# A change to a kernel

A Trainium2 kernel in raw Bass. Each change is traced through the code before it is run; then its result is given, and at the end why.

## The inputs

From the reference program:

~~~python
D_MODEL = 1024
BATCH = 1
SEQ = 1024
DEPTH = 1
N_META = 16
SSD_HEAD_DIM = 64
SSD_INNER = D_MODEL
SSD_HEADS = SSD_INNER // SSD_HEAD_DIM
SSD_GROUPS = 2
SSD_STATE = 128
SSD_CONV = 4
CHUNK = 128
SB_HEAD_DIM = 64
SB_WIDTH = D_MODEL
SB_HEADS = SB_WIDTH // SB_HEAD_DIM
Q_BLOCK = 128
MIX_WIDTH = SSD_INNER + SB_WIDTH
D_FF = 256 * ((8 * D_MODEL // 3 + 255) // 256)
FFN_CONV = 3
EPS = 1e-6
XBC_WIDTH = SSD_INNER + 2 * SSD_GROUPS * SSD_STATE
OFF_Z = 0
OFF_XBC = OFF_Z + SSD_INNER
OFF_DT = OFF_XBC + XBC_WIDTH
OFF_Q = OFF_DT + SSD_HEADS
OFF_K = OFF_Q + SB_WIDTH
OFF_V = OFF_K + SB_WIDTH
IN_COLS = OFF_V + SB_WIDTH
D_MIX = D_MODEL
NORM_EPS = 1e-6
GLA_HEADS = 4
GLA_DK = 64
GLA_DV = 128
GLA_KW = GLA_HEADS * GLA_DK
GLA_VW = GLA_HEADS * GLA_DV
GLA_GATE_RANK = 16
GLA_TAU = 16.0
GLA_CHUNK = 64
RWKV_HEAD = 64
RWKV_W = D_MIX - GLA_VW
RWKV_HEADS = RWKV_W // RWKV_HEAD
RWKV_DECAY_RANK = 64
RWKV_A_RANK = 64
RWKV_GN_EPS = 64e-5
GLA_IN = sum(GLA_SPLITS)
def setup_inputs(seed=0):
    out = dict(first_inputs(seed))
    for name, value in second_inputs(seed + 1).items():
        if name != "x":
            out[name + "_2"] = value
    return out
def setup_inputs(seed=0):
    import zlib
    import numpy as np
    out = dict(_drawn_inputs(seed))
    spreads = {}
    factors = {'ssd_conv_b': 5.757,
     'ffn_conv_b': 8.0,
     'gla_gate_bias_2': 5.15,
     'gla_norm_w_2': 4.399,
     'rwkv_w_up_2': 5.16,
     'rwkv_a0_2': 6.796,
     'rwkv_k_k_2': 15.944,
     'rwkv_k_a_2': 3.761,
     'rwkv_ln_w_2': 4.801,
     'rwkv_ln_b_2': 22.3}
    for name, (base, spread) in spreads.items():
        noise = np.random.default_rng([zlib.crc32(name.encode()), seed]).standard_normal(out[name].shape)
        drawn = base * np.exp(spread * noise) if base else spread * noise
        out[name] = __import__('jax').numpy.asarray(drawn.astype(out[name].dtype))
    for name, factor in factors.items():
        out[name] = (out[name] * factor).astype(out[name].dtype)
    return out
~~~

## The kernel

This version passes the check below. Parts that the changes do not touch are left out, as marked.

~~~python
from contextlib import ExitStack
import math
import concourse.bass as bass
from concourse import mybir
F32 = mybir.dt.float32
F16 = mybir.dt.float16
BF16 = mybir.dt.bfloat16
U32 = mybir.dt.uint32
ALU = mybir.AluOpType
ACT = mybir.ActivationFunctionType
P = 128
D = 1024
DB = D // P
SEQ, META = 1024, 16
T = META + SEQ
BANK = 512
NT = 3
TB = 348
TW = NT * TB
NCH = 9
TP = NCH * P
HD = 64
HEADS = 16
PAIRS = HEADS // 2
XBC_B = 12
CONV = 4
# ... lines 27 to 32 left out
_COLS = {}
# ... lines 34 to 45 left out
class Phase(ExitStack):
# ... lines 47 to 51 left out
    def semaphore(self, name):
        self.used.append(self.nc.alloc_semaphore(name=name))
        return self.used[-1]
    def clear(self):
        for sem in Phase.cleared:
            self.nc.release_semaphore(sem)
        for sem in self.used:
            self.nc.gpsimd.sem_clear(sem)
        Phase.cleared[:] = self.used
class Chain:
    def __init__(self, eng, sem, base=0, alone=None):
        self.eng, self.sem, self.base, self.n, self.alone = eng, sem, base, 0, alone
    def __call__(self, ins):
# ... lines 65 to 68 left out
        else:
            self.eng.wait_ge(self.sem, self.base + self.n)
def lone_wait(S, pool, sem, value):
    pool.wait_ge(sem, value)
    pool.sem_inc(S.waited, 1)
def col(S, name, i=0, n=1):
    at, _ = _COLS[name]
    return S.cols[:, at + i:at + i + n]
def dcol(S, name, b, per=1, j=0):
    at, _ = _COLS[name]
# ... lines 79 to 81 left out
def linear_buffers(nc, ctx, w, first, kb, tag, side="left", parts=1, raw=None, like=None):
# ... lines 83 to 92 left out
    L.step = ctx.semaphore(f"w_cut_step_{tag}")
# ... lines 94 to 113 left out
def cut_first(nc, S, pool, L, slots=SLOTS):
    for s in range(L.slots_cut, slots):
        step = Chain(pool, L.step, 2 * s)
# ... lines 117 to 121 left out
def cut_weights(nc, S, pool, L, nb):
    cut_first(nc, S, pool, L)
    def one(i, s):
        step = Chain(pool, L.step, i * (2 * SLOTS) + 2 * s, alone=S)
# ... lines 126 to 135 left out
def products(nc, pe, L, xs, banks, first, nb, nt=NT, tb=TB, t0=0, after=None, ready=None):
    if first == 0:
        nc.tensor.sem_inc(L.products, SLOTS)
    def one(i, s, await_input=False):
        pe.wait_ge(L.emptied, i * SLOTS + (s + 1))
        for part in range(L.parts):
            w = s if L.parts == 1 else part
            pe.wait_ge(L.cut, (i * SLOTS + s) * L.parts + (part + 1))
# ... lines 144 to 181 left out
def norm_cut(nc, ctx, tag, src, g, kb, width, hi, lo, side="right"):
# ... lines 183 to 185 left out
    N.ysd, N.used, N.cut, N.cut_v = (ctx.semaphore(f"{n}_{tag}") for n in ("ys", "y_high", "y_cut", "y_cut_v"))
# ... lines 187 to 222 left out
def norm_phase(nc, S, tag, src, g, kb, width, out, nt=NT, tb=TB, ahead=None, sync=None, extra=None, load=None, then=None):
    kind = out[0]
    with Phase(nc) as ctx:
# ... lines 226 to 229 left out
        sem = lambda n: ctx.semaphore(f"{n}_{tag}")
        squared, odd, paired, summed, log, root, ysd, added, added_v = (sem(n) for n in (
            "squared", "odd_squared", "paired", "summed", "log", "root", "ysd", "added", "added_v"))
        landed = [sem(f"x_landed{k}") for k in range(kb)] if load else []
        padded = sem("x_padded")
        then_squared, then_summed, then_log = (sem(n) for n in ("then_squared", "then_summed", "then_log"))
# ... lines 236 to 241 left out
        ps = S.ps[:, 0:nt, 0:tb]
# ... lines 243 to 343 left out
def constants_phase(nc, S, A):
    with Phase(nc) as ctx:
        sem = lambda n: ctx.semaphore(n)
        loaded, filled = sem("params_loaded"), sem("masks_filled")
# ... lines 348 to 381 left out
def xbc_phase(nc, S, L, N, ahead):
    with Phase(nc) as ctx:
        raw = ctx.enter_context(nc.sbuf_tensor("xbc_raw", [P, SLOTS, CONV - 1 + TW], F32))
        acc = ctx.enter_context(nc.sbuf_tensor("xbc_acc", [P, SLOTS, TW], F32))
        sem = lambda n: ctx.semaphore(n)
        N.y = [raw[:, s, CONV - 1:] for s in range(SLOTS)] + [acc[:, s, :] for s in range(SLOTS)]
        zeroed, copied, conv, conv_step, silu = (sem(n) for n in ("conv_zeroed", "raw_copied", "conv_done", "conv_step", "silu_done"))
        with nc.Block() as block:
# ... lines 390 to 403 left out
            def _(act):
                nc.scalar.sem_inc(L.emptied, SLOTS)
# ... lines 406 to 408 left out
                with act.Fori(0, XBC_B // SLOTS) as i:
                    for s in range(SLOTS):
                        act.wait_ge(L.products, done(L, i * SLOTS + s))
                        act.wait_ge(conv, i * SLOTS + (s + 1))
                        nc.scalar.activation(fm(raw[:, s, CONV - 1:]), psum_tn(S, s)[:, :, 0:TB], ACT.Copy,
                                             scale=1.0 / WSCALE).then_inc(copied, 1)
                        act.wait_ge(copied, i * SLOTS + (s + 1))
                        nc.scalar.sem_inc(L.emptied, 1)
# ... lines 417 to 420 left out
            def _(dve):
                cut_by_vector(nc, S, dve, N)
                nc.vector.memset(raw[:, :, 0:CONV - 1], 0.0).then_inc(zeroed, 1)
                nc.vector.sem_inc(conv, SLOTS)
                nc.vector.sem_inc(silu, SLOTS)
                with dve.Fori(0, XBC_B // SLOTS) as i:
                    for s in range(SLOTS):
                        b = i * SLOTS + s
                        step = Chain(dve, conv_step, b * (CONV - 1))
                        dve.wait_ge(copied, i * SLOTS + (s + 1))
# ... lines 431 to 444 left out
Z_AHEAD = 2 * NT
Z_STEP = [3, 3] + [2] * 6 + [0]
Z_GATE = {0: 3, 3: 5, 5: 6, 7: DB}
def z_plan():
    at, fill, done_ = Z_AHEAD, [], []
# ... lines 450 to 454 left out
Z_FILL, Z_DONE = z_plan()
# ... lines 456 to 459 left out
def ssd_phase(nc, S, L, Lq):
    QUADS, QH = 4, 4
    with Phase(nc) as ctx:
        sb = lambda n, shape: ctx.enter_context(nc.sbuf_tensor(n, shape, F32))
        sem = lambda n: ctx.semaphore(n)
# ... lines 465 to 477 left out
        (s_low, s_act, s_dt, s_scan, s_cum, s_dat, s_tok, s_zero, s_lin, s_out, s_silu, s_cb, s_xt, s_off, s_diag, s_st,
         s_ea, s_tot, s_seg, s_exp, s_dec, s_gap, s_bt, s_cbm, s_m, s_xdt, s_t, s_y, s_decd, s_state, s_xdec) = (sem("ssd_" + n) for n in (
            "low", "act", "dt", "scan", "cum", "dat", "tok", "zero", "lin", "out", "silu", "cb", "xt", "off", "diag", "st",
            "ea", "tot", "seg", "exp", "dec", "gap", "bt", "cbm", "m", "xdt", "t", "y", "decd", "state", "xdec"))
        s_row = [[sem(f"ssd_row{i}{g}") for g in range(2)] for i in range(2)]
        ps = S.ps
# ... lines 484 to 487 left out
        at = lambda c: slice(c * P, (c + 1) * P)
        with nc.Block() as block:
            @block.sync
            def _(sp):
                def rows(c, g):
                    if c >= 2:
                        sp.wait_ge(s_diag, 2 * (c - 2) + g + 1)
                    sp.dma_start(seg2[:, c % 2, 8 * g:8 * g + 8, :], cum_d[8 * g:8 * g + 8, at(c)].partition_broadcast(P)).then_inc(s_row[c % 2][g], 16)
# ... lines 496 to 500 left out
                sp.wait_ge(s_scan, NCH)
# ... lines 502 to 517 left out
            def _(pool):
                def cut(b):
# ... lines 520 to 522 left out
                    nc.gpsimd.tensor_scalar(raw, raw, WSCALE, 1.0, ALU.mult, ALU.mult).then_inc(L.step, 1)
                    pool.wait_ge(L.step, 2 * b + 1)
                    pool.wait_ge(s_lin, NT * (b - SLOTS + 1))
                    nc.gpsimd.tensor_scalar(hi, raw, 1.0, 1.0, ALU.mult, ALU.mult).then_inc(L.step, 1)
                    pool.wait_ge(L.step, 2 * b + 2)
# ... lines 528 to 546 left out
                for s in range(SLOTS):
                    pool.wait_ge(s_lin, NT * (DB - SLOTS + s + 1))
                    cut_first(nc, S, pool, Lq, s + 1)
            @block.tensor
            def _(pe):
                def linear(g):
                    b, n = g // NT, g % NT
                    pe.wait_ge(L.cut, b + 1)
                    if g >= 2:
                        pe.wait_ge(s_out, g - 1)
# ... lines 557 to 562 left out
                    last.then_inc(s_lin, 1)
# ... lines 564 to 610 left out
                pe.wait_ge(s_scan, NCH)
# ... lines 612 to 641 left out
            def _(act):
                def place(g):
                    b, n = g // NT, g % NT
                    act.wait_ge(s_lin, g + 1)
                    nc.scalar.activation(S.z[:, b, n * TB:(n + 1) * TB], lin_ps(g), ACT.Copy, scale=1.0 / WSCALE).then_inc(s_out, 1)
                def gates(b0, b1):
                    if b0 == b1:
                        return
                    act.wait_ge(s_out, NT * b1)
# ... lines 651 to 666 left out
                def begin(c):
# ... lines 668 to 672 left out
                    rows = seg2[:, s, :, :].rearrange("p (b a) n -> p b a n", a=2)
                    for a in range(2):
                        nc.scalar.activation(ea2[a * HD:(a + 1) * HD, s, :, :], rows[a * HD:(a + 1) * HD, :, a, :], ACT.Exp).then_inc(s_ea, 1)
# ... lines 676 to 705 left out
                for c in range(NCH):
                    fill, more = Z_FILL[c], c + 1 < NCH
                    if more:
# ... lines 709 to 712 left out
                    if more:
# ... lines 714 to 718 left out
                    if more:
# ... lines 720 to 725 left out
                    if more:
# ... lines 727 to 734 left out
            def _(dve):
# ... lines 736 to 765 left out
                def output(c, g):
# ... lines 767 to 769 left out
                    nc.vector.tensor_tensor(S.xbc[:, mine, at(c)], yt[:, mine, :], diag_ps.rearrange("p (a n) -> p a n", a=4), ALU.add).then_inc(s_y, 1)
# ... lines 771 to 794 left out
                for c in range(NCH):
                    x = S.dt[:, 1, at(c)]
                    nc.vector.tensor_tensor_scan(x, x, x, 0.0, ALU.add, ALU.min).then_inc(s_scan, 1)
# ... lines 798 to 810 left out
                for c in range(NCH):
                    more = c + 1 < NCH
# ... lines 813 to 816 left out
                    if more:
# ... lines 818 to 822 left out
                    if more:
# ... lines 824 to 836 left out
QKV_B = 3 * PAIRS
NSTEP = 9
STEPS = PAIRS * NSTEP
LAG = 2
GROUPS = 3 * NT
class Step:
    def __init__(self, n):
        self.n, self.p, self.j = n, n // NSTEP, n % NSTEP
        self.rows = P if self.j else META
        self.keys = META + P * self.j
        self.wide = min(self.keys, SEQ)
        self.q0 = META + P * (self.j - 1) if self.j else 0
        self.k0 = SEQ - P * self.j
        self.slot = self.j % 3
    def cuts(self):
        return [(at, min(at + BANK, self.wide)) for at in range(0, self.wide, BANK)]
# ... lines 853 to 855 left out
ATT = [Step(n) for n in range(STEPS)]
def turns():
    out, count = {}, {"all": 0, "full": 0, "meta": 0, "pv": 0}
    for s in range(STEPS + LAG):
        mine = []
        if s < STEPS and ATT[s].j == 1:
            mine += [("v", ATT[s].p, i) for i in range(3)]
        if s >= LAG:
            mine += [("w", s - LAG, i) for i in range(1 + len(ATT[s - LAG].full()))]
        out[s] = []
        for kind, of, i in mine:
            r = Names()
            r.kind, r.of, r.i, r.at = kind, of, i, count["all"]
            count["all"] += 1
            if kind == "w":
                form = "full" if i else "meta"
                r.slot, r.form = count[form], form
                count[form] += 1
                r.pv = count["pv"]
                count["pv"] += 1
            out[s].append(r)
    return out
TURNS = turns()
LAST_TURN = {n: TURNS[n + LAG][-1].at for n in range(STEPS)}
# ... lines 880 to 885 stand in the diff
        sem = lambda n: ctx.semaphore(f"att_{n}")
        sb = lambda n, shape, dt=F32: ctx.enter_context(nc.sbuf_tensor(f"att_{n}", shape, dt))
        q, k, v = sb("q", [P, 2, T]), sb("k", [P, 2, T]), sb("v", [P, T + META])
        vt, vm = sb("v_tokens", [P, 2, NSTEP - 1, P]), sb("v_meta", [2 * META, 2, P])
        beta = [sb(f"beta{i}", [P, 2, min(META + P * (6 + i), SEQ)]) for i in range(3)]
        keep = sb("keep", [P, 2, SEQ])
        mq = sb("meta_weights", [P, 3, 2, META])
        beta_more, keep_more = sb("beta_more", [P, 2, META]), sb("keep_more", [P, 2, META])
# ... lines 894 to 901 stand in the diff
        ytile = lambda n: slice(n * TB, (n + 1) * TB)
        flat = S.ps[:, :, :].rearrange("p a n -> p (a n)")
# ... lines 904 to 910 stand in the diff
            @block.sync
            def _(sp):
                for b in range(SLOTS, QKV_B):
                    sp.wait_ge(L.cut, b - SLOTS + 1)
                    sp.dma_start(L.raw[:, b % SLOTS, :], L.w[L.first + b]).then_inc(L.landed[b % SLOTS], 16)
                for s in range(SLOTS):
                    sp.wait_ge(L.cut, QKV_B - SLOTS + s + 1)
                    sp.dma_start(Lo.raw[:, s, :], Lo.w[2 * s]).then_inc(Lo.landed[s], 16)
            @block.gpsimd
            def _(pool):
                def cut(b, part):
                    w = b % SLOTS
                    raw, hi, lo = L.raw[:, w, :], L.hi[:, w, :], L.lo[:, w, :]
                    if part == 0:
                        pool.wait_ge(L.landed[w], 16 * (b // SLOTS + 1))
                        nc.gpsimd.tensor_scalar(raw, raw, WSCALE, 1.0, ALU.mult, ALU.mult).then_inc(L.step, 1)
                    elif part == 1:
                        pool.wait_ge(L.step, 2 * b + 1)
                        pool.wait_ge(s_lin, NT * (b - SLOTS + 1))
                        nc.gpsimd.tensor_scalar(hi, raw, 1.0, 1.0, ALU.mult, ALU.mult).then_inc(L.step, 1)
                    else:
                        pool.wait_ge(L.step, 2 * b + 2)
# ... lines 933 to 946 stand in the diff
                for part in range(3):
                    cut(3, part)
                cut(4, 0)
                for n in range(STEPS + 1):
                    if n >= 1:
                        for a in range(2):
                            weights(n - 1, a)
                    if n < STEPS:
                        b, part = 3 * ATT[n].p + 4 + (ATT[n].j + 1) // 3, (ATT[n].j + 1) % 3
                        if b < QKV_B:
                            cut(b, part)
                    if n < STEPS and ATT[n].p == PAIRS - 1 and ATT[n].j in (1, 2):
                        s = ATT[n].j - 1
                        pool.wait_ge(s_lin, NT * (QKV_B - SLOTS + s + 1))
                        cut_first(nc, S, pool, Lo, s + 1)
            @block.tensor
            def _(pe):
                def linear(g, k0, k1):
                    b, n = g // NT, g % NT
                    if k0 == 0:
                        pe.wait_ge(L.cut, b + 1)
                        if g >= 2:
                            pe.wait_ge(s_out, g - 1)
# ... lines 970 to 975 left out
                    if k0 < k1 == DB:
                        last.then_inc(s_lin, 1)
                def scores(n):
                    t = ATT[n]
                    if t.j == 0:
                        pe.wait_ge(s_out, GROUPS * t.p + 2 * NT)
                    pe.wait_ge(s_keep, 2 * n)
                    qs = [q[half(a), t.p % 2, t.q0:t.q0 + t.rows] for a in range(2)]
                    ks = [k[half(a), t.p % 2, t.k0:T] for a in range(2)]
                    for lo_, hi_ in t.cuts():
                        for a in range(2):
                            last = nc.tensor.matmul(z_ps(a)[0:t.rows, lo_:hi_], qs[a], ks[a][:, lo_:hi_], start=True, stop=(lo_ > 0))
                    for a in range(2):
                        last = nc.tensor.matmul(z_ps(a)[0:t.rows, 0:t.rows], S.one16[0:t.rows, 0:t.rows], S.never16[0:t.rows, P - t.rows:P],
                                                start=False, stop=True)
                    if t.j == 3:
                        for a in range(2):
# ... lines 993 to 999 stand in the diff
                            pe.wait_ge(s_out, GROUPS * (r.of + 1))
                        for m in range(4 * r.i, min(4 * r.i + 4, NSTEP)):
                            if m == NSTEP - 1:
                                last = nc.tensor.transpose(turn_ps[0:2 * META, 0:P], v[:, m * P:T + META], S.ident[:, :])
                            else:
                                last = nc.tensor.transpose(turn_ps[:, (m % 4) * P:(m % 4 + 1) * P], v[:, m * P:(m + 1) * P], S.ident[:, :])
                    else:
# ... lines 1007 to 1016 stand in the diff
                def values(r):
                    t = ATT[r.of]
                    pe.wait_ge(s_copied, r.at + 1)
                    if r.i == 0:
                        if r.of:
                            pe.wait_ge(s_o, r.of)
                        last = nc.tensor.matmul(o_ps(r.of), vm[:, t.p % 2, :], wm[:, r.slot % 2, 0:t.rows],
                                                start=True, stop=(t.j == 0), skip_group_check=True)
                    else:
                        for i, (a, m) in enumerate(t.full()[r.i - 1]):
                            last = nc.tensor.matmul(o_ps(r.of)[half(a)], vt[:, t.p % 2, NSTEP - 1 - t.j + m, half(a)], wt[:, r.slot % WT, i, :],
                                                    start=False, stop=(m == t.j - 1), skip_group_check=True)
                    last.then_inc(s_pv, 1)
                for g in range(GROUPS):
                    linear(g, 0, DB)
                    if g == NT - 1:
                        pe.wait_ge(s_yacc, DB - 1)
# ... lines 1034 to 1042 stand in the diff
                        if g < QKV_B * NT:
                            linear(g, DB * i // len(rounds), DB * (i + 1) // len(rounds))
                        if i and rounds[i - 1].kind == "w":
                            values(rounds[i - 1])
                    if rounds and rounds[-1].kind == "w":
# ... lines 1048 to 1053 stand in the diff
                    b, n = g // NT, g % NT
                    p, kind = b // 3, b % 3
                    w = min(TB, T - n * TB)
                    act.wait_ge(s_lin, g + 1)
                    if kind == 0:
                        if p >= 2:
                            act.wait_ge(s_z, NSTEP * (p - 1))
                        out = q[:, p % 2, n * TB:n * TB + w]
                    else:
                        if kind == 2 and p >= 1:
                            act.wait_ge(s_turn, V_TURN[p - 1] + 1)
                        x = k[:, p % 2, :] if kind == 1 else v[:, :]
                        first, end = T - 1 - n * TB, T - 1 - n * TB - w
                        out = x[:, first:end:-1] if end >= 0 else x[:, first::-1]
                        if kind == 2 and n == 0:
                            nc.scalar.activation(v[:, T + META - 1:T - 1:-1], lin_ps(g)[:, 0:META], ACT.Copy, scale=1.0 / WSCALE)
                    nc.scalar.activation(out, lin_ps(g)[:, 0:w], ACT.Copy, scale=1.0 / WSCALE).then_inc(s_out, 1)
                def odds(n, i):
                    t, a = ATT[n], i // 2
                    u = 2 * n + a
                    if i == 0:
                        act.wait_ge(s_z, n + 1)
                        if n >= 3:
                            act.wait_ge(s_turn, LAST_TURN[n - 3] + 1)
                    out, scale, done_ = ((beta[t.slot], 0.125, s_beta), (keep, -0.125, s_keep))[i % 2]
                    if i % 2 and u >= 2:
# ... lines 1080 to 1091 stand in the diff
                            act.wait_ge(s_pv, LAST_PV[NSTEP * (r.of - 1) - 1] + 1)
                        if r.i == 2:
                            nc.scalar.activation(vm[:, r.of % 2, half(0)], turn_ps[0:2 * META, half(0)], ACT.Copy, scale=S.of_head[0:2 * META, 0:1])
                            nc.scalar.activation(vm[:, r.of % 2, half(1)], turn_ps[0:2 * META, half(1)], ACT.Copy,
                                                 scale=S.of_head[0:2 * META, 1:2]).then_inc(s_copied, 1)
                            return
                        out, of = vt[:, r.of % 2, 4 * r.i:4 * r.i + 4, :], turn_ps.rearrange("p (a n) -> p a n", n=P)
                    elif r.form == "meta":
                        if r.slot >= 2:
                            act.wait_ge(s_pv, PV_OF["meta", r.slot - 2] + 1)
                        rows = ATT[r.of].rows
                        out, of = wm[:, r.slot % 2, 0:rows], turn_ps[0:2 * META, 0:rows]
                    else:
                        if r.slot >= WT:
                            act.wait_ge(s_pv, PV_OF["full", r.slot - WT] + 1)
                        n = len(ATT[r.of].full()[r.i - 1])
                        out, of = wt[:, r.slot % WT, 0:n, :], turn_ps[:, 0:n * P].rearrange("p (a n) -> p a n", n=P)
                    nc.scalar.activation(out, of, ACT.Copy).then_inc(s_copied, 1)
                def store(n):
                    t = ATT[n]
                    act.wait_ge(s_pv, LAST_PV[n] + 1)
                    nc.scalar.activation(S.z[:, t.p, t.q0:t.q0 + t.rows], o_ps(n), ACT.Copy).then_inc(s_o, 1)
# ... lines 1114 to 1117 left out
                    nc.scalar.activation(ysq[(i - 1) % 2] if i else yacc, S.z[:, i, 0:TW], ACT.Square).then_inc(s_ysq, 1)
                    if i in (2, 5, 7):
                        place(i // 3)
                for n in range(NT):
                    act.wait_ge(s_ysum, n + 1)
                    nc.scalar.activation(N.rs[:, ytile(n)], ysums[n], ACT.Ln, scale=1.0 / (DB * P), bias=S.eps[:, 0:1]).then_inc(s_yln, 1)
                act.wait_ge(s_yln, NT)
                nc.scalar.activation(N.rs[:, :], N.rs[:, :], ACT.Exp, scale=-0.5).then_inc(s_yroot, 1)
                nc.scalar.preload_act_table(ACT.Sigmoid)
                for j in range(DB):
                    act.wait_ge(N.ysd, j + 1)
# ... lines 1129 to 1135 stand in the diff
                            odds(s, i)
                        if i < len(rounds):
                            copy(rounds[i])
                    if s + GROUPS < QKV_B * NT:
# ... lines 1140 to 1145 stand in the diff
                    dve.wait_ge(s_ysq, k + 1)
                    if k >= 2:
                        dve.wait_ge(s_yacc, k - 1)
                    nc.vector.tensor_tensor(yacc, yacc, ysq[(k - 1) % 2], ALU.add).then_inc(s_yacc, 1)
                dve.wait_ge(s_yroot, 1)
                cut_by_vector(nc, S, dve, N)
                dve.wait_ge(N.used, N.kb)
                dve.wait_ge(N.cut_v, N.kb // 4)
                dve.wait_ge(N.cut, N.kb - N.kb // 4)
                nc.vector.memset(prod[:, :, 0:1], 1.0).then_inc(s_one, 1)
                dve.wait_ge(s_one, 1)
                def scan(n, a):
# ... lines 1158 to 1164 stand in the diff
                        nc.vector.tensor_tensor_scan(out[:, 1:t.keys], x, x, 1.0, ALU.mult, ALU.min).then_inc(s_scan, 1)
                        return
                    x, more = keep[:, a, 0:t.wide], keep_more[:, a, 0:META - 1]
                    nc.vector.tensor_tensor_scan(out[:, 1:t.wide + 1], x, x, 1.0, ALU.mult, ALU.min).then_inc(s_part, 1)
# ... lines 1169 to 1177 stand in the diff
        @block.sync
        def _(sp):
            stream_weights(sp, L, nb * L.parts)
        @block.gpsimd
        def _(pool):
            if norm:
                cut_by_pool(nc, pool, norm)
            cut_weights(nc, S, pool, L, nb * L.parts)
        @block.tensor
        def _(pe):
            products(nc, pe, L, xs, banks, 0, nb, nt, tb, t0, ready=cut_ready(norm, norm_from) if norm else None)
        if plus is None:
            @block.scalar
            def _(act):
                nc.scalar.sem_inc(L.emptied, SLOTS)
                if norm:
                    cut_by_scalar(nc, act, norm)
                for first, end, func in ((0, nb if silu is None else silu, ACT.Copy), (silu, nb, ACT.Silu)):
                    if first is None:
# ... lines 1197 to 1210 left out
        else:
            @block.vector
            def _(dve):
                nc.vector.sem_inc(L.emptied, SLOTS)
# ... lines 1215 to 1219 left out
OUT_FULL = 2
# ... lines 1221 to 1225 left out
def out_parts():
# ... lines 1227 to 1232 left out
    for i, x in enumerate(parts):
# ... lines 1234 to 1237 left out
        if not same:
            loads.append(x)
# ... lines 1240 to 1249 left out
def link(ctx, tag, w, src, add, hi, lo, post_g, pre_g, buf, r=0):
# ... lines 1251 to 1253 left out
    (C.summed, C.ln, C.root, C.made, C.added, C.sq, C.acc, C.x, C.high, C.low) = (
        ctx.semaphore(f"{n}_{tag}") for n in ("summed", "ln", "root", "made", "added", "sq", "acc", "x", "high", "low"))
# ... lines 1256 to 1292 left out
def link_sum(nc, S, pe, C, i, of=None):
    if i:
        pe.wait_ge(C.acc, (DB - 1) * (C.r + 1))
    nc.tensor.matmul(C.buf.sums(i), S.ones[:, :], C.buf.acc if of is None else of, start=True, stop=True).then_inc(C.summed, 1)
def out_phase(nc, S, A, L, Lu, N, y1, hs, acc):
    x = S.xhi, S.xlo
    with Phase(nc) as ctx:
        sem = lambda n: ctx.semaphore("o_" + n)
        sb = lambda n, shape: ctx.enter_context(nc.sbuf_tensor("out_" + n, shape, F32))
# ... lines 1302 to 1305 left out
        s_zsq, s_zacc, s_zsum, s_zln, s_zroot, s_whi, s_cut, s_pr, s_sq, s_acc, s_h = (sem(n) for n in (
            "zsq", "zacc", "zsum", "zln", "zroot", "whi", "cut", "products", "sq", "acc", "h"))
        s_landed = [sem(f"landed{i}") for i in range(RING)]
        slots = [(Lu, 0), (Lu, 1), (L, 0), (L, 1)]
        part_of = lambda kind, i: {"raw": slots[i % RING][0].raw, "hi": slots[i % RING][0].hi, "lo": slots[i % RING][0].lo}[kind][:, slots[i % RING][1], :]
# ... lines 1311 to 1323 left out
        with nc.Block() as block:
            @block.sync
            def _(sp):
                for i in range(SLOTS):
                    nc.sync.sem_inc(s_landed[i], 16)
# ... lines 1329 to 1353 left out
            def _(pe):
                def part(y):
# ... lines 1356 to 1380 left out
                for y in OUT_PARTS:
                    p, v = divmod(y.unit - OUT_FULL, OUT_PASS)
# ... lines 1383 to 1389 left out
                    part(y)
# ... lines 1391 to 1395 left out
            def _(act):
# ... lines 1397 to 1415 left out
                nc.scalar.sem_inc(s_whi, SLOTS)
# ... lines 1417 to 1465 left out
            def _(dve):
# ... lines 1467 to 1469 left out
                def more(u):
                    b, tiles = OUT_UNITS[u]
                    cols = slice(tiles[0] * TB, (tiles[-1] + 1) * TB)
                    of = sq[:, :, :].rearrange("p a n -> p (a n)") if u < OUT_FULL else sq[:, (u - OUT_FULL) % NT, :]
# ... lines 1474 to 1476 left out
                    nc.vector.tensor_tensor(acc[:, cols], acc[:, cols], of, ALU.add).then_inc(s_acc, 1)
                nc.vector.sem_inc(s_cut, SLOTS)
# ... lines 1479 to 1521 left out
FTAPS = 3
def ffn_up_phase(nc, S, L, hs, ssq):
    last = slice(2 * TB, TW)
    with Phase(nc) as ctx:
        sb = lambda n: ctx.enter_context(nc.sbuf_tensor(n, [P, TW], F32))
        sem = lambda n: ctx.semaphore("ffn_" + n)
# ... lines 1528 to 1537 left out
        s_zero, s_raw, s_step, s_conv, s_gelu, s_f, s_hi, s_lo = (sem(n) for n in ("zero", "raw", "step", "conv", "gelu", "f", "hi", "lo"))
        with nc.Block() as block:
# ... lines 1540 to 1546 left out
            def _(pe):
# ... lines 1548 to 1554 left out
                nc.tensor.sem_inc(L.products, SLOTS)
# ... lines 1556 to 1571 left out
            def _(act):
                nc.scalar.sem_inc(L.emptied, SLOTS)
# ... lines 1574 to 1582 left out
                with act.Fori(0, FFB) as i:
# ... lines 1584 to 1587 left out
                    nc.scalar.sem_inc(L.emptied, 1)
# ... lines 1589 to 1592 left out
                    nc.scalar.sem_inc(L.emptied, 1)
            @block.vector
            def _(dve):
# ... lines 1596 to 1600 left out
                with dve.Fori(0, FFB) as i:
                    step = Chain(dve, s_step, i * (FTAPS - 1))
# ... lines 1603 to 1615 left out
def ffn(nc, S, A, layer, L, hs, ssq):
    with ExitStack() as ctx:
        sb = lambda n, shape, dt: ctx.enter_context(nc.sbuf_tensor(n, shape, dt, side="right"))
        S.fhi, S.flo = sb("f_hi", [P, FFB, TW], F16), sb("f_lo", [P, FFB, TW], F16)
# ... lines 1620 to 1627 left out
SUB = 64
# ... lines 1629 to 1645 left out
def second_masks(nc, S, pool, s_set):
    step = Chain(pool, s_set)
# ... lines 1648 to 1658 left out
def second_in_phase(nc, S, A, L, N, W, D, plast):
    with Phase(nc) as ctx:
        sem = lambda n: ctx.semaphore("si_" + n)
# ... lines 1662 to 1686 left out
        (s_up, s_lin, s_out, s_w64, s_hi, s_x, s_sum, s_ab, s_bon, s_g, s_tanh, s_sg, s_a, s_sq, s_ex, s_ln, s_rs, s_exps, s_step, s_mixed, s_kk,
         s_cum, s_em, s_max, s_am, s_rkr, s_rv, s_kn, s_bn, s_fin, s_pool, s_asb, s_at, s_solve, s_inv, s_cols, s_y, s_gv, s_ga) = (sem(n) for n in (
            "up", "lin", "out", "w64", "hi", "x", "sum", "ab", "bon", "g", "tanh", "sg", "a", "sq", "ex", "ln", "rs", "exps", "step", "mixed", "kk",
            "cum", "em", "max", "am", "rkr", "rv", "kn", "bn", "fin", "pool", "asb", "at", "solve", "inv", "cols", "y", "gv", "ga"))
        s_parked = [sem(f"parked{b}") for b in range(RWKV_P)]
        s_tp, s_tok, s_gs, s_gam, s_ds, s_st, s_o, s_oc, s_gsq, s_ss, s_ssc = (sem("g" + n) for n in (
# ... lines 1693 to 1697 left out
        turn_ps = S.ps[:, 4:6, :].rearrange("p a n -> p (a n)")[:, 0:6 * P]
# ... lines 1699 to 1715 left out
        with nc.Block() as block:
            @block.sync
            def _(sp):
                sp.dma_start(up[:, :], A["decay_a_up"]).then_inc(s_up, 16)
                sp.dma_start(gate_up[:, :], A["gate_up"]).then_inc(s_up, 16)
                def park(b):
                    for kind, src, ready in ((KAP_KIND, kap, None), (BT_KIND, bt, (s_fin, b + 1)), (RT_KIND, ub(b, R_), (s_rv, 2 * b + 2)),
# ... lines 1723 to 1727 left out
                        sp.dma_start(D.units[:, :, kind, b, :].rearrange("c p t -> p c t"), src.rearrange("p (c t) -> p c t", t=P)).then_inc(s_parked[b], 16)
# ... lines 1729 to 1754 left out
            def _(pool):
# ... lines 1756 to 1765 left out
                def keys(b):
# ... lines 1767 to 1785 left out
            def _(pe):
                ready = cut_ready(N)
                def linear(i, between):
                    pe.wait_ge(L.cut, i + 1)
                    if i >= SLOTS:
                        pe.wait_ge(s_out, i - SLOTS + 1)
# ... lines 1792 to 1809 left out
                    last.then_inc(s_lin, 1)
# ... lines 1811 to 1826 left out
                def removal(b):
# ... lines 1828 to 1833 left out
                    for c in range(NUNIT):
                        for par in range(2):
                            for hh in range(2):
                                rows, cols = slice(hh * HD, (hh + 1) * HD), slice((2 * c + par) * SUB, (2 * c + par + 1) * SUB)
# ... lines 1838 to 1840 left out
                def unit_turns(c):
                    pe.wait_ge(s_gv, 9)
                    pe.wait_ge(s_out, GLA0 + GV + GLA_HEADS)
# ... lines 1844 to 1860 left out
                def unit_outputs(c):
# ... lines 1862 to 1865 left out
                    for n in range(2):
                        pe.wait_ge(s_st, 2 * c + n)
                        for h in range(GLA_HEADS):
                            at = (h // 2) * P + n * SUB
                            last = nc.tensor.matmul(o_ps[h % 2][:, at:at + SUB], gst[head(h), (2 * c + n) % 3, h // 2, :], q[head(h), h // 2, unit(c, n)],
                                                    start=False, stop=(n == 1 and h >= 2))
                    last.then_inc(s_o, 1)
# ... lines 1873 to 1882 left out
                for i in range(SECOND_B + 2):
# ... lines 1884 to 1887 left out
                    b, kind = divmod(i - R0, 3)
# ... lines 1889 to 1905 left out
                    if i == GLA0 + 2:
                        pe.wait_ge(s_out, GLA0 + GLR + 1)
# ... lines 1908 to 1921 left out
            def _(act):
                def high(i):
                    if i < SECOND_B:
                        act.wait_ge(s_w64, i)
                        if i >= SLOTS:
                            act.wait_ge(s_lin, i - SLOTS + 1)
                        nc.scalar.activation(L.hi[:, i % SLOTS, :], L.raw[:, i % SLOTS, :], ACT.Copy).then_inc(s_hi, 1)
                def empty(i):
                    act.wait_ge(s_lin, i + 1)
# ... lines 1931 to 1946 left out
                    nc.scalar.activation(fm(place(i), 2), banks(i), func, scale=1.0 / WSCALE).then_inc(s_out, 1)
# ... lines 1948 to 1974 left out
                def unit_out(c):
                    act.wait_ge(s_o, c + 1)
# ... lines 1977 to 2016 left out
            def _(dve):
                cut_by_vector(nc, S, dve, N)
                step = Chain(dve, s_step)
# ... lines 2020 to 2082 left out
                def substitute(n0, n1):
# ... lines 2084 to 2088 left out
                    for n in range(n0, n1):
                        w = HALF - 1 - n
                        part = tmp[:, 0:2 * n * w].rearrange("p (s j i) -> p s j i", s=2, j=n)
# ... lines 2092 to 2140 left out
                def unit_state(c):
                    dve.wait_ge(s_ds, c + 1)
                    for n in range(2):
                        at = 2 * c + n
# ... lines 2145 to 2160 left out
def rwkv_units_phase(nc, S, D, W, plast, L, merged, parked_h, back):
    H = RWKV_H
    with Phase(nc) as ctx:
        sb = lambda n, shape: ctx.enter_context(nc.sbuf_tensor("ru_" + n, shape, F32))
        sem = lambda n: ctx.semaphore("ru_" + n)
        part = lambda ap, at, n: ap[:, at:at + n]
# ... lines 2167 to 2186 left out
        s_mean, s_dev, s_sq, s_var, s_ln, s_rs, s_v, s_hi, s_lo, s_gl, s_grs, s_gv, s_ghi, s_glo, s_back, s_lin, s_res = (sem("f" + n) for n in (
            "mean", "dev", "sq", "var", "ln", "rs", "v", "hi", "lo", "gl", "grs", "gv", "ghi", "glo", "back", "lin", "res"))
        s_bonus = [sem(f"bonus{s}") for s in range(2)]
        FSTEPS = 3
# ... lines 2191 to 2211 left out
        with nc.Block() as block:
# ... lines 2213 to 2255 left out
            def _(pe):
# ... lines 2257 to 2278 left out
                def turned(c, b, kind):
# ... lines 2280 to 2336 left out
                def values(c):
                    s = c % 2
                    pe.wait_ge(s_gc, c + 1)
                    for k, h in kh:
                        nc.tensor.matmul(h_ps[k][half(h), state_cols(h)], tkv[sub(k), s, 0, h % RWKV_P, h // RWKV_P, :],
                                         tkv[sub(k), s, 1, h % RWKV_P, h // RWKV_P, :], start=first(h), stop=False)
                    for k, h in kh:
                        last = nc.tensor.matmul(h_ps[k][half(h), state_cols(h)], tokb[sub(k), h % RWKV_P, h // RWKV_P, :], nw[sub(k), h, 1, :],
                                                start=False, stop=False)
                    last.then_inc(s_h, 1)
                    for h in ORDER:
                        last = nc.tensor.matmul(y_ps[half(h), y_cols(h)], nw[:, h, 1, :], rb[:, s, h, :], start=False, stop=False)
                    last.then_inc(s_hy, 1)
                def recur(c, k):
# ... lines 2351 to 2359 left out
                    for h in ORDER:
                        at = (h % RWKV_P) * P + k * SUB
# ... lines 2362 to 2431 left out
            def _(dve):
# ... lines 2433 to 2452 left out
                def keys(c):
# ... lines 2454 to 2465 left out
                def result(c):
                    step = Chain(dve, s_v, FSTEPS * c)
                    yc, bc, at = y[:, c % 2, :, :], bonus[:, c % 2, :, :], slice(c * P, (c + 1) * P)
# ... lines 2469 to 2579 left out
    return nc.dram_tensor(name, shape, dt, kind="Internal").ap()
def second_layer(nc, S, A, out):
# ... lines 2582 to 2588 left out
    with Phase(nc) as ctx:
        sb = lambda e, n, shape, dt=F32, **kw: e.enter_context(nc.sbuf_tensor(n, shape, dt, **kw))
        S.same, S.incl2 = (sb(ctx, n, [P, P]) for n in ("same_chunk", "incl2"))
        S.incl, S.excl, S.eye2 = (sb(ctx, n, [P, SUB]) for n in ("incl", "excl", "eye2"))
        S.scan = sb(ctx, "scan_starts", [P, SEQ])
        plast = sb(ctx, "rwkv_last", [P, RWKV_P, NSUB])
        s_set, s_parked, s_result = (ctx.semaphore(n) for n in ("masks_set", "h_parked", "result_out"))
        S.xhi, S.xlo = (sb(ctx, n, [P, DB, SEQ], F16, side="right") for n in ("second_x_hi", "second_x_lo"))
# ... lines 2597 to 2614 left out
def persistent(nc, ctx, S):
    sb = lambda n, shape, dt=F32: ctx.enter_context(nc.sbuf_tensor(n, shape, dt))
    S.cols = sb("params", [P, NCOL])
    S.ones = sb("ones", [P, P])
    S.ident = sb("ident", [P, P])
    S.upper = sb("upper", [P, P])
    S.strict = sb("strict", [P, P])
    S.one16, S.never16 = sb("one16", [P, P], BF16), sb("never16", [P, P], BF16)
    S.eps = sb("eps", [P, 1])
    S.gn_eps = sb("gn_eps", [P, 1])
    S.of_head = sb("of_head", [P, 2])
    S.waited = ctx.enter_context(nc.semaphore("waited"))
    S.ps = ctx.enter_context(nc.psum_tensor("ps", [P, 8, BANK], F32))
def program(nc, A, out):
    with ExitStack() as ctx:
        S = Names()
# ... lines 2631 to 2633 left out
        S.z = ctx.enter_context(nc.sbuf_tensor("z", [P, DB, TP], F32))
        x_scope = ExitStack()
        S.free_x = x_scope.close
        S.xhi, S.xlo = (x_scope.enter_context(nc.sbuf_tensor(n, [P, DB, TW], F16)) for n in ("x_hi", "x_lo"))
# ... lines 2638 to 2664 left out
        S.h = S.z[:, :, 0:TW]
        S.h_flat = S.z[:, :, :].rearrange("p a n -> p (a n)")
# ... lines 2667 to 2669 left out
def lay_out(inputs):
# ... lines 2671 to 2673 left out
    def put(name, a, per=1):
        at, n = _COLS[name]
# ... lines 2676 to 2684 left out
        elif name in ("ssd_dt_bias", "ssd_a_log"):
# ... lines 2686 to 2728 left out
~~~

## The check

Each version is built for the chip and then run in the instruction-level simulator with its race detector on. The run must end, and the outputs must be finite and agree with the reference within bounds. A version can fail by a data race, a semaphore race, a deadlock, NaN or inf, wrong values, a read of memory that it has not written, or a refusal by the build. The simulator fills memory that was never written with NaN and refuses most reads of bytes that still belong to an earlier tile.

## Change 1, to the kernel above

~~~diff
--- before.py
+++ after.py
@@ -880,6 +880,13 @@
 PV_OF = {(r.form, r.slot): r.pv for s in TURNS for r in TURNS[s] if r.kind == "w"}
 LAST_PV = {n: TURNS[n + LAG][-1].pv for n in range(STEPS)}
 V_TURN = {p: max(r.at for r in TURNS[p * NSTEP + 1] if r.kind == "v") for p in range(PAIRS)}
+ALONE = STEPS - NSTEP
+ALONE_TURNS = [r for s in range(ALONE, STEPS + LAG) for r in TURNS[s]]
+FIRST_ALONE = ALONE_TURNS[0].at
+TURN_BANKS = (0, 1, 6)
+def weights_by(u):
+    p, v = divmod(u, 2 * NSTEP)
+    return 2 * (NSTEP - 1) * p + max(0, v - 1)
 def attention_phase(nc, S, L, Lo, N):
     WT = 3
     with Phase(nc) as ctx:
@@ -894,8 +901,8 @@
         prod = sb("kept", [P, 3, TW])
         wt, wm = sb("w_turned", [P, WT, 4, P]), sb("w_meta", [2 * META, 2, P])
         N.y = [prod[:, j, :] for j in range(2)]
-        (s_lin, s_out, s_z, s_beta, s_keep, s_one, s_scan, s_w, s_turn, s_copied, s_pv, s_o, s_more, s_part) = (sem(n) for n in (
-            "lin", "out", "z", "beta", "keep", "one", "scan", "w", "turn", "copied", "pv", "o", "more", "part"))
+        (s_lin, s_out, s_z, s_beta, s_keep, s_one, s_scan, s_w, s_turn, s_copied, s_pv, s_o, s_more, s_part, s_meta) = (sem(n) for n in (
+            "lin", "out", "z", "beta", "keep", "one", "scan", "w", "turn", "copied", "pv", "o", "more", "part", "meta"))
         s_ysq, s_yacc, s_ysum, s_yln, s_yroot = (sem("y" + n) for n in ("sq", "acc", "sum", "ln", "root"))
         yacc, ysq = prod[:, 2, :], [prod[:, j, :] for j in range(2)]
         ysums = [S.ps[:, 2 + n, 0:TB] for n in range(NT)]
@@ -904,7 +911,7 @@
         lin_ps = lambda g: S.ps[:, g % 2, 0:TB]
         z_ps = lambda a: flat[:, (2 + 2 * a) * BANK:(4 + 2 * a) * BANK]
         z_more = flat[:, 2 * BANK:6 * BANK].rearrange("p (a n) -> p a n", a=2)[:, :, BANK:BANK + META]
-        turn_ps = S.ps[:, 6, :]
+        turn_bank = lambda r: S.ps[:, 6 if r.at < FIRST_ALONE else TURN_BANKS[(r.at - FIRST_ALONE) % 3], :]
         half = lambda a: slice(a * HD, (a + 1) * HD)
         o_ps = lambda n: S.ps[:, 7, 0:ATT[n].rows]
         with nc.Block() as block:
@@ -933,14 +940,13 @@
                         nc.gpsimd.tensor_tensor(lo, raw, hi, ALU.subtract).then_inc(L.cut, 1)
                 def weights(n, a):
                     t, u = ATT[n], 2 * n + a
-                    x = beta[t.slot][0:t.rows, a, 0:t.wide]
+                    main = t.keys - META
+                    if not main:
+                        return
+                    x = beta[t.slot][0:t.rows, a, 0:main]
                     pool.wait_ge(s_scan, u + 1)
                     pool.wait_ge(s_beta, u + 1)
-                    main = t.keys - META
-                    m = x[:, main:t.keys] if t.keys == t.wide else beta_more[:, a, :]
-                    if main:
-                        nc.gpsimd.tensor_tensor(x[:, 0:main], x[:, 0:main], prod[0:t.rows, u % 3, 0:main], ALU.mult)
-                    nc.gpsimd.tensor_tensor(mq[0:t.rows, t.slot, a, :], m, prod[0:t.rows, u % 3, main:t.keys], ALU.mult).then_inc(s_w, 1)
+                    nc.gpsimd.tensor_tensor(x, x, prod[0:t.rows, u % 3, 0:main], ALU.mult).then_inc(s_w, 1)
                 for part in range(3):
                     cut(2, part)
                 cut_by_pool(nc, pool, N)
@@ -993,7 +999,11 @@
                             last = nc.tensor.matmul(z_more[:, a, :], q[half(a), t.p % 2, T - P:T], k[half(a), t.p % 2, SEQ:T], start=True, stop=True)
                     last.then_inc(s_z, 1)
                 def turn(r):
-                    if r.at:
+                    turn_ps = turn_bank(r)
+                    if r.at >= FIRST_ALONE:
+                        pe.wait_ge(s_out, GROUPS * PAIRS)
+                        pe.wait_ge(s_copied, r.at - 2)
+                    elif r.at:
                         pe.wait_ge(s_copied, r.at)
                     if r.kind == "v":
                         if r.i == 0:
@@ -1007,10 +1017,11 @@
                         t = ATT[r.of]
                         w = beta[t.slot]
                         if r.i == 0:
-                            pe.wait_ge(s_w, 2 * r.of + 2)
+                            pe.wait_ge(s_meta, 2 * r.of + 2)
                             last = nc.tensor.transpose(turn_ps[0:2 * META, 0:t.rows], mq[0:t.rows, t.slot, :, :].rearrange("p a n -> p (a n)"),
                                                        S.ident[0:t.rows, 0:t.rows])
                         else:
+                            pe.wait_ge(s_w, weights_by(2 * r.of + 1))
                             for i, (a, m) in enumerate(t.full()[r.i - 1]):
                                 last = nc.tensor.transpose(turn_ps[:, i * P:(i + 1) * P], w[:, a, m * P:(m + 1) * P], S.ident[:, :])
                     last.then_inc(s_turn, 1)
@@ -1034,9 +1045,8 @@
                         for n in range(NT):
                             nc.tensor.matmul(ysums[n], S.ones[:, :], yacc[:, ytile(n)], start=True, stop=True).then_inc(s_ysum, 1)
                 pe.wait_ge(s_yln, NT)
-                for s in range(STEPS + LAG):
-                    if s < STEPS:
-                        scores(s)
+                for s in range(ALONE):
+                    scores(s)
                     rounds, g = TURNS[s], s + GROUPS
                     for i, r in enumerate(rounds):
                         turn(r)
@@ -1048,6 +1058,21 @@
                         values(rounds[-1])
                     if not rounds and g < QKV_B * NT:
                         linear(g, 0, DB)
+                turned = []
+                def values_behind(n, step=None):
+                    while len(turned) > n or turned and step is not None and turned[0] not in TURNS[step]:
+                        r = turned.pop(0)
+                        if r.kind == "w":
+                            values(r)
+                for s in range(ALONE, STEPS + LAG):
+                    if s < STEPS:
+                        scores(s)
+                    for r in TURNS[s]:
+                        turn(r)
+                        turned.append(r)
+                        values_behind(2)
+                    values_behind(2, s)
+                values_behind(0)
             @block.scalar
             def _(act):
                 def place(g):
@@ -1080,12 +1105,13 @@
                         act.wait_ge(s_scan, u - 1)
                     if i == 3 and t.j == 3:
                         if t.p:
-                            act.wait_ge(s_w, 2 * (n - 3))
+                            act.wait_ge(s_meta, 2 * (n - 3))
                             act.wait_ge(s_turn, LAST_TURN[n - 4] + 1)
                         nc.scalar.activation(beta_more[:, :, :], z_more, ACT.Sigmoid, scale=0.125)
                         nc.scalar.activation(keep_more[:, :, :], z_more, ACT.Sigmoid, scale=-0.125).then_inc(s_more, 1)
                     nc.scalar.activation(out[0:t.rows, a, 0:t.wide], z_ps(a)[0:t.rows, 0:t.wide], ACT.Sigmoid, scale=scale).then_inc(done_, 1)
                 def copy(r):
+                    turn_ps = turn_bank(r)
                     act.wait_ge(s_turn, r.at + 1)
                     if r.kind == "v":
                         if r.of >= 2:
@@ -1129,7 +1155,7 @@
                     nc.scalar.activation(N.hi[:, j, 0:N.width], N.y[j % len(N.y)], ACT.Copy).then_inc(N.used, 1)
                     if NT + j < GROUPS:
                         place(NT + j)
-                for s in range(STEPS + LAG):
+                for s in range(ALONE):
                     rounds = TURNS[s]
                     for i in range(max(4, len(rounds))):
                         if s < STEPS and i < 4:
@@ -1140,6 +1166,18 @@
                         place(s + GROUPS)
                     if s >= LAG:
                         store(s - LAG)
+                for s in range(ALONE, STEPS + LAG):
+                    rounds = TURNS[s]
+                    for i in range(4):
+                        if s < STEPS:
+                            odds(s, i)
+                        if i < 2 and i < len(rounds):
+                            copy(rounds[i])
+                        if i == 1 and s > ALONE:
+                            store(s - LAG - 1)
+                    for r in rounds[2:]:
+                        copy(r)
+                store(STEPS - 1)
             @block.vector
             def _(dve):
                 for k in range(1, DB):
@@ -1158,7 +1196,8 @@
                     t, u = ATT[n], 2 * n + a
                     dve.wait_ge(s_keep, u + 1)
                     if u >= 3:
-                        dve.wait_ge(s_w, u - 2)
+                        dve.wait_ge(s_w, weights_by(u - 3))
+                        dve.wait_ge(s_meta, u - 2)
                     out = prod[0:t.rows, u % 3, :]
                     if t.keys == t.wide:
                         x = keep[0:t.rows, a, 0:t.keys - 1]
@@ -1169,9 +1208,17 @@
                     dve.wait_ge(s_more, t.p + 1)
                     dve.wait_ge(s_part, 2 * t.p + a + 1)
                     nc.vector.tensor_tensor_scan(out[:, t.wide + 1:t.keys], more, more, out[:, t.wide:t.wide + 1], ALU.mult, ALU.min).then_inc(s_scan, 1)
+                def meta_weights(n, a):
+                    t, u = ATT[n], 2 * n + a
+                    dve.wait_ge(s_scan, u + 1)
+                    dve.wait_ge(s_beta, u + 1)
+                    main = t.keys - META
+                    m = beta[t.slot][0:t.rows, a, main:t.keys] if t.keys == t.wide else beta_more[:, a, :]
+                    nc.vector.tensor_tensor(mq[0:t.rows, t.slot, a, :], m, prod[0:t.rows, u % 3, main:t.keys], ALU.mult).then_inc(s_meta, 1)
                 for s in range(STEPS):
                     for a in range(2):
                         scan(s, a)
+                        meta_weights(s, a)
 def linear_phase(nc, S, L, xs, nb, out, nt=NT, tb=TB, t0=0, plus=None, after=None, silu=None, norm=None, norm_from=0):
     banks = lambda s: S.ps[:, nt * s:nt * s + nt, :]
     with nc.Block() as block:
~~~

### Trace

1. Hunks in order.
 - Constants: `ALONE` = 72 - 9 = 63, `FIRST_ALONE`, `TURN_BANKS`, `weights_by`.
 - New semaphore `s_meta`.
 - `turn_ps` (bank 6) becomes `turn_bank(r)`, which is bank 6 and later 0, 1, 6 in rotation.
 - Pool `weights` keeps only the main product and skips j = 0. The meta product into `mq` moves to VectorE.
 - `turn` gets new waits. The PE loop is split at step 63, and the tail runs `values` two turns behind.
 - ACT gets a wait on `s_meta` for `beta_more`, and its own tail loop with `store` one step later.
 - `scan` waits on both semaphores, and `meta_weights` is added.

2. Does `weights_by(u)` count pool increments through unit u inclusively? Pool increments once per unit except for v = 0, 1 of each pair (`if not main: return`, since keys = 16). v = 0 and 1 give 16p; v = 2 gives 16p + 1; v = 17 gives 16p + 16; the next pair at v = 0 gives 16(p + 1). These match the real totals.

3. Is `prod` slot u % 3 free when `scan` rewrites it? Its readers are pool (`weights_by(u - 3)`) and VectorE (`s_meta` >= u - 2, which means unit u - 3 is finished). u = 3 is step 1, a = 1: it waits for `s_w` >= 0 and `s_meta` >= 1, and unit 0 had no pool reader. u = 21 waits for weights_by(18) = 16, so pair 0 is complete, and for `s_meta` >= 19. Both readers are covered.

4. Operands of `meta_weights`. j = 0: `beta[0][0:16, a, 0:16]` times `prod[0:16, u%3, 0:16]`. j = 7: main 896, keys 912, and beta[1] is 912 wide. j = 8: keys 1040 exceeds wide 1024, so it reads `beta_more[:, a, :]` and prod 1024:1040, within 1044. All are F32 in SBUF and start at partition 0, so there is no quadrant mismatch of the kind the Trainium skill's VectorE page warns of. `s_scan` >= u + 1 makes VectorE wait for its own scan, which that page requires. `beta_more` is written before `s_more`, for which the j = 8 scan has already waited.

5. Do pool and VectorE clash on beta? Pool rewrites 0:main in place; VectorE reads main:keys. The bytes are disjoint and both wait for `s_beta`.

6. When may `mq` and beta be rewritten? `odds(n, 0)` waits for `LAST_TURN[n - 3] + 1`. PE issues that turn after the meta turn, which waited for `s_meta` >= 2(n - 3) + 2, and the full turns waited for `s_w`. The VectorE read of beta and the pool write are therefore finished. `meta_weights(n)` waits for `s_beta`, behind that same wait, so the transpose of the old `mq` is finished too. For `beta_more` at j = 3, `s_meta` >= 2(n - 3) covers units through step n - 4, the previous pair's j = 8. That also implies its scan of `keep_more` is over.

7. Does PE read only finished weights? A meta turn waits for `s_meta` 2·of + 2; a full turn waits for weights_by(2·of + 1), both heads. j = 0 has no pool increment; the round count `1 + len(full())` rests on `full()`, which is left out, but nothing lies beyond the meta keys at j = 0.

8. Banks 0 and 1 belonged to `lin_ps`. Linear groups run to g = 62 + 9 = 71 inside `range(ALONE)`, and ACT places 71 at the end of its step 62. A tail turn waits for `s_out` >= 72, so both banks are drained. Turn F+0 uses bank 0, F+1 bank 1, F+2 bank 6. F+2 waits for `s_copied` >= F, so the last old turn is copied out. F+3 on bank 0 waits for F+1, so F is copied. The PSUM page's rule that two engines must not meet in one bank is kept. `copy` uses the same `turn_bank(r)`.

9. Is the order of `values` still that of `r.pv`? `turned` is a FIFO fed in TURNS order and v entries are dropped, so yes. Step 62 of the first loop has issued its last `values`, so the list starts empty.

10. Stores: the first loop ends with store(60); s = 64 does store(61), up to s = 73 store(70), then store(71). Each happens once. `values` of a meta waits for `s_o` >= n, the store of n - 1.

11. Can the tail deadlock? At most two entries are carried over from a step. `full()` presumably groups four blocks a turn; its definition is left out, and the checks below use that size.
 - s = 63: values(m61) needs `s_o` >= 61, met by store(60).
 - s = 64: turns v0 and v1 pop the two leftovers of 61; ACT copies v0 and v1, then store(61). values(m62) comes after later turns and finds `s_o` = 62.
 - s = 65: one round. The second argument, `values_behind(2, s)`, flushes what is not in TURNS[65], so store(62) is met.
 - s = 66: turn m64, turn f64, then values(m63) with `s_o` >= 63, met; store(63) follows.
 - s = 68: turn m66 pops m65, turn f66a pops f65, turn f66b pops m66, which waits for store(65). ACT reaches store(65) after copies 0 and 1, and it needs only f65. No cycle.

12. Does ACT block on `wt` (three slots) before the store? Copy of rounds[1], the first full, needs the full three back; leftovers are at most the last two turns, so it is already valued. Later copies, such as f70d needing f70a, come after the store, and values(f70a) is issued after turn f70c. `wm` needs the meta two back: m65 needs m63, valued in s = 66.

13. Cross-engine cycle through scans? `odds(s, 1)` needs scan(s - 1, 0) and `odds(s, 3)` needs scan(s - 1, 1). On VectorE the latter sits behind meta_weights(s - 1, 0), which needs beta(s - 1, 0), written by ACT in the previous step. The pool weights needed are of steps s - 3 and s - 2, behind betas already written; pool's `s_lin` waits of 69 and 72 are met by step 62. `scores(s)` needs `s_keep` >= 2s, from ACT's earlier odds. No engine waits forward.

14. `vt` and `vm` of pair 7 use slot 1. Their copies at s = 64 wait for `LAST_PV[53]`; pair 6 values still pending use slot 0. values(m63) waits for a copy after the v copies.

15. Weighing. Each moved reader has a matching wait: `s_meta` for `prod`, `mq` and `beta_more`, and `weights_by` with the right count. One added semaphore is small, though the full total is not printed. The riskiest new access is the transpose into banks 0 and 1, closed by `pe.wait_ge(s_out, GROUPS * PAIRS)` and `pe.wait_ge(s_copied, r.at - 2)`. The tail order with late stores is next, and it closes in step 11. The forecast is a pass; the remaining doubt is in the left-out `full()`.

Verdict before the run: it passes the check (chance of passing: 90 in 100).

### Result

The version passed the check. It also gave the right result on a Trainium2 chip.

## Why change 1 passed

A near version failed with a semaphore race:

~~~text
SemaphoreRace: DVE (I-10400) waits for semaphore $203 att_w >= 17, which can be met by Pool (I-3459) (incremented it to 17) and also by Pool (I-3466) (incremented it to 19), Pool (I-3467) (incremented it to 20): on hardware the wait may pass after either.
~~~

From that version to this one:

~~~diff
--- before.py
+++ after.py
@@ -885,4 +885,7 @@
 FIRST_ALONE = ALONE_TURNS[0].at
 TURN_BANKS = (0, 1, 6)
+def weights_by(u):
+    p, v = divmod(u, 2 * NSTEP)
+    return 2 * (NSTEP - 1) * p + max(0, v - 1)
 def attention_phase(nc, S, L, Lo, N):
     WT = 3
@@ -940,5 +943,4 @@
                     main = t.keys - META
                     if not main:
-                        nc.gpsimd.sem_inc(s_w, 1)
                         return
                     x = beta[t.slot][0:t.rows, a, 0:main]
@@ -1020,5 +1022,5 @@
                                                        S.ident[0:t.rows, 0:t.rows])
                         else:
-                            pe.wait_ge(s_w, 2 * r.of + 2)
+                            pe.wait_ge(s_w, weights_by(2 * r.of + 1))
                             for i, (a, m) in enumerate(t.full()[r.i - 1]):
                                 last = nc.tensor.transpose(turn_ps[:, i * P:(i + 1) * P], w[:, a, m * P:(m + 1) * P], S.ident[:, :])
@@ -1058,6 +1060,6 @@
                         linear(g, 0, DB)
                 turned = []
-                def values_behind(n):
-                    while len(turned) > n:
+                def values_behind(n, step=None):
+                    while len(turned) > n or turned and step is not None and turned[0] not in TURNS[step]:
                         r = turned.pop(0)
                         if r.kind == "w":
@@ -1070,4 +1072,5 @@
                         turned.append(r)
                         values_behind(2)
+                    values_behind(2, s)
                 values_behind(0)
             @block.scalar
@@ -1194,5 +1197,6 @@
                     dve.wait_ge(s_keep, u + 1)
                     if u >= 3:
-                        dve.wait_ge(s_w, u - 2)
+                        dve.wait_ge(s_w, weights_by(u - 3))
+                        dve.wait_ge(s_meta, u - 2)
                     out = prod[0:t.rows, u % 3, :]
                     if t.keys == t.wide:
~~~

The place most likely to break was the count on `s_w` once j = 0 gave Pool nothing to compute. This version returns there without an increment, and `weights_by(u)` counts only the multiplies: 16 per pair, so weights_by(16) = 15 and weights_by(18) = 16. Every `s_w` increment now rides on a Pool `tensor_tensor`.

The near version kept one increment per unit with `nc.gpsimd.sem_inc(s_w, 1)`. Its `dve.wait_ge(s_w, u - 2)` at u = 19 is the wait for 17, meant for unit 16's multiply. The increments to 19 and 20 are, by count, those of units 18 and 19: the two bare ones of pair 1's j = 0. The message says they can also meet that wait.

The PSUM page gives the rule: the sequencer waits only for earlier instructions to be dispatched, so a standalone increment can fire while one is in flight; the increment belongs on the producing instruction. By that page `prod` slot 1 could be rewritten while Pool still reads it; the near version's chip behaviour was not run.

The new waits are `dve.wait_ge(s_w, weights_by(u - 3))` with `dve.wait_ge(s_meta, u - 2)`, and `pe.wait_ge(s_w, weights_by(2 * r.of + 1))`.

The trace in hindsight. Steps 2, 3 and 7 decided it: they match `weights_by` to the real increments and give each reader of `prod` its own wait.

What is missing is a question rather than a number. The trace never asked which other increments could meet an `s_w` wait, or whether any stood apart from a compute instruction. Step 2 only notes that the skipped units add nothing, which is the very point that keeps the count safe.

Steps 11 and 12 rest on the left-out `full()`, with four blocks a turn assumed; step 13's 69 and 72 rest on the left-out `SLOTS`. The pass settles the tail order, the late stores and the bank rotation for the simulator, and the right result on the chip agrees.

To carry over. When an engine's work is dropped for some loop units, check that no standalone semaphore increment replaces it unless it is ordered after each wait that does not count it, or after the increments that such a wait counts: otherwise it can overtake a multiply still in flight, so recount the waits over the increments carried by compute instructions.
